# A change to a kernel

A Trainium2 kernel in raw Bass. Each change is traced through the code before it is run; then its result is given, and at the end why.

## The inputs

From the reference program:

~~~python
D_MODEL = 1024
BATCH = 1
SEQ = 256
DEPTH = 1
MIX_WIDTH = D_MODEL
HEAD_DIM = 64
ATTN_WIDTH = MIX_WIDTH // 2
N_ATTN_HEADS = ATTN_WIDTH // HEAD_DIM
CONV_WIDTH = MIX_WIDTH - ATTN_WIDTH
CONV_GROUPS = 8
CONV_KERNEL = 31
MOBA_BLOCK = 256
MOBA_TOPK = 3
Q_CHUNK = 32
N_BUCKETS = 32
MAX_DISTANCE = 1024
FFN_HIDDEN = 2816
FFN_CONV = 3
EPS = 1e-6
NEG = -1e30
kernel_name = "hymba_moba_conformer_convffn_adaln"
_drawn_inputs = setup_inputs
def setup_inputs(seed: int = 0) -> dict:
    key = jax.random.key(seed)
    ks = jax.random.split(key, 20)
    D, F = D_MODEL, FFN_HIDDEN
    n_in = 3 * ATTN_WIDTH + 2 * CONV_WIDTH
    nrm = jax.random.normal
    f32 = jnp.float32
    return {
        "x": nrm(ks[0], (BATCH, SEQ, D), f32),
        "c": nrm(ks[1], (BATCH, D), f32),
        "rel_bias": 0.5 * nrm(ks[2], (N_ATTN_HEADS, N_BUCKETS), f32),
        "ada_w": 0.5 * D ** -0.5 * nrm(ks[3], (DEPTH, D, 6 * D), f32),
        "ada_b": 0.02 * nrm(ks[4], (DEPTH, 6 * D), f32),
        "norm1_g": 1.0 + 0.05 * nrm(ks[5], (DEPTH, D), f32),
        "w_in": D ** -0.5 * nrm(ks[6], (DEPTH, D, n_in), f32),
        "q_norm_g": 1.0 + 0.05 * nrm(ks[7], (DEPTH, HEAD_DIM), f32),
        "k_norm_g": 1.0 + 0.05 * nrm(ks[8], (DEPTH, HEAD_DIM), f32),
        "conv_dw_w": CONV_KERNEL ** -0.5 * nrm(ks[9], (DEPTH, CONV_KERNEL, CONV_WIDTH), f32),
        "conv_dw_b": 0.02 * nrm(ks[10], (DEPTH, CONV_WIDTH), f32),
        "conv_norm_g": 1.0 + 0.05 * nrm(ks[11], (DEPTH, CONV_WIDTH), f32),
        "conv_norm_b": 0.02 * nrm(ks[12], (DEPTH, CONV_WIDTH), f32),
        "w_out": MIX_WIDTH ** -0.5 * nrm(ks[13], (DEPTH, MIX_WIDTH, D), f32),
        "norm2_g": 1.0 + 0.05 * nrm(ks[14], (DEPTH, D), f32),
        "w_up": D ** -0.5 * nrm(ks[15], (DEPTH, D, 2 * F), f32),
        "ffn_dw_w": FFN_CONV ** -0.5 * nrm(ks[16], (DEPTH, FFN_CONV, 2 * F), f32),
        "ffn_dw_b": 0.02 * nrm(ks[17], (DEPTH, 2 * F), f32),
        "w_down": F ** -0.5 * nrm(ks[18], (DEPTH, F, D), f32),
    }
def setup_inputs(seed=0):
    import zlib
    import numpy as np
    out = dict(_drawn_inputs(seed))
    spreads = {}
    factors = {'rel_bias': 2.933,
     'ada_b': 2.775,
     'norm1_g': 6.585,
     'q_norm_g': 8.0,
     'k_norm_g': 8.0,
     'conv_dw_b': 8.0,
     'conv_norm_g': 7.189,
     'conv_norm_b': 29.733,
     'norm2_g': 3.757,
     'ffn_dw_b': 8.0}
    for name, (base, spread) in spreads.items():
        noise = np.random.default_rng([zlib.crc32(name.encode()), seed]).standard_normal(out[name].shape)
        drawn = base * np.exp(spread * noise) if base else spread * noise
        out[name] = __import__('jax').numpy.asarray(drawn.astype(out[name].dtype))
    for name, factor in factors.items():
        out[name] = (out[name] * factor).astype(out[name].dtype)
    return out
~~~

## The kernel

This version passes the check below. Parts that the changes do not touch are left out, as marked.

~~~python
import math
from contextlib import ExitStack
import numpy as np
import concourse.bass as bass
from concourse import mybir
D_MODEL, SEQ = 1024, 256
HEADS, HEAD_DIM = 8, 64
CONV_TAPS, FFN_TAPS = 31, 3
FFN_HIDDEN = 2816
N_BUCKETS, MAX_DISTANCE = 32, 1024
EPS, NEG = 1e-6, -1e30
P = 128
KT = D_MODEL // P
ST = SEQ // P
CT = D_MODEL // 2 // P
FT = FFN_HIDDEN // P
SLOT = 2048
ADA_GROUPS = [(0, 1, 2, 3), (4, 5, 10, 11), (6, 7, 8, 9)]
UP_DOWN = [("up", 0), ("up", 1)]
for _i in range(FT // 2):
    if _i + 1 < FT // 2:
        UP_DOWN += [("up", 2 * _i + 2), ("up", 2 * _i + 3)]
# ... lines 23 to 30 left out
for _s in [("conv", j) for j in range(FIRST, CT)] + [("qk", j) for j in range(CT)] + [("v", 0), ("v", 1)]:
    if _s not in STREAM:
        STREAM.append(_s)
    for _ in range(ADA_AFTER.get(_s, 0)):
# ... lines 35 to 39 left out
OUT_TILES = list(range(KT))
def loads():
# ... lines 42 to 53 left out
    at = order.index(("scale2", 0))
    return order[:at] + ahead + order[at:]
LOADS = loads()
ROWS_USED = {x: n for n, x in enumerate(x for x in LOADS if x[0] in ("ada", "first_half", "scale2"))}
SPLIT = [x for x in STREAM if x[0] != "ada"]
FROM = {x: n for n, x in enumerate(STREAM)}
AT = {x: n for n, x in enumerate(LOADS)}
SP_AT = {x: m for m, x in enumerate(SPLIT)}
# ... lines 62 to 68 left out
COLS = {}
_at = 0
for _name, _n in [("c", KT), ("norm1_g", KT), ("norm2_g", KT), ("sh1_b", KT), ("sc1_b", KT), ("sh2_b", KT),
                  ("sc2_b", KT), ("conv_w", CT * CONV_TAPS), ("conv_b", CT), ("gn_g", CT), ("gn_b", CT),
                  ("ffn_w", 2 * FT * FFN_TAPS), ("ffn_b", 2 * FT), ("q_g", 1), ("k_g", 1)]:
# ... lines 74 to 89 left out
def hymba_layer(nc, stream, x_t, x_rows, cols_in, ada_b_gates, rel_bias, out):
# ... lines 91 to 95 left out
    with ctx:
# ... lines 97 to 100 left out
        bank = [ctx.enter_context(nc.psum_tensor(f"bank{i}", [P, 512], f32)) for i in range(8)]
# ... lines 102 to 106 left out
        act_parts = sb("act_parts", [P, 2 * KT + 1, SEQ], f32r)
        act_hi, act_lo = act_parts[:, 0:2 * KT:2, :], act_parts[:, 1:2 * KT:2, :]
# ... lines 109 to 152 left out
        rms2 = sb("rms2", [P, ST])
        rinv2 = sb("rinv2", [P, ST])
        tmp = qk
        ug = bias[:, 0:4, :].rearrange("p (t g) s -> p t g s", t=2)
        silu_g = bias[:, 4:6, :]
        hid = bias[:, 6:8, :]
        up_sum = glu[:, :, 0:SEQ].rearrange("p (t g) s -> p t g s", t=2)
        out_rows = xmod[:, :, :].rearrange("p (i a) b -> p i (a b)", i=2 * ST)
        hid_hi = sb("hid_hi", [P, 4, SEQ], f32r)
        hid_lo = sb("hid_lo", [P, 4, SEQ], f32r)
        eps = sb("eps", [P, 1])
        spare = sb("spare", [P, 2])
        raw_ready = [sem(f"raw_ready{i}") for i in range(RAW)]
        cols_ready, xt_left, xt_right, x_again = (sem(s) for s in ("cols_ready", "xt_left", "xt_right", "x_again"))
        gates_b_ready, table_ready, table_negated = sem("gates_b_ready"), sem("table_ready"), sem("table_negated")
        rows_filled, rows_stored, bias_ready = sem("rows_filled"), sem("rows_stored"), sem("bias_ready")
        norm1_copied, norm1_turned, norm1_read, norm1_scale = (
            sem(s) for s in ("norm1_copied", "norm1_turned", "norm1_read", "norm1_scale"))
        qk_rs_hi, gn_rs_hi, groups_ready = sem("qk_rs_hi"), sem("gn_rs_hi"), sem("groups_ready")
        pool_step, ones_ready, consts_ready = sem("pool_step"), sem("ones_ready"), sem("consts_ready")
        ada_used, w_used = sem("ada_used"), sem("w_used")
        lo_pool, lo_shared = sem("lo_pool"), sem("lo_shared")
        hi_piece, lo_piece = sem("hi_piece"), sem("lo_piece")
        hi_done, lo_done = sem("hi_done"), sem("lo_done")
        silu_c_ready, xsq_left, xsq_right, ssq_ready, rms_ready = (
            sem(s) for s in ("silu_c_ready", "xsq_left", "xsq_right", "ssq_ready", "rms_ready"))
        mod_rows_ready, mod_cols_ready = sem("mod_rows_ready"), sem("mod_cols_ready")
        mod_cols_read = sem("mod_cols_read")
        gates_turned, g1_ready, gates_stored, gate2_ready = (
            sem(s) for s in ("gates_turned", "g1_ready", "gates_stored", "gate2_ready"))
        sh2_rows, g2_step, g2_summed, g2_rows = (sem(s) for s in ("sh2_rows", "g2_step", "g2_summed", "g2_rows"))
        xn_full, xn_hi, xn_lo, xn_lo_pool = (sem(s) for s in ("xn_full", "xn_hi", "xn_lo", "xn_lo_pool"))
        sig_ready, glu_ready = sem("sig_ready"), sem("glu_ready")
        first_tap, tap = sem("first_tap"), sem("tap")
        qk_raw, qk_sq_ready, qk_ssq, qk_rows_out, qk_rows_turned, qk_std, qk_inverted, qk_turned, qk_rs, qk_bc, qk_normed = (
            sem(s) for s in ("qk_raw", "qk_sq_ready", "qk_ssq", "qk_rows_out", "qk_rows_turned", "qk_std", "qk_inverted", "qk_turned", "qk_rs", "qk_bc", "qk_normed"))
        v_ready, rinv_ready, xhat_ready, mixed = sem("v_ready"), sem("rinv_ready"), sem("xhat_ready"), sem("mixed")
        scores, biased, exped, inverted, weighed, turned, turned_copied, attended, att_hi, att_lo = (
            sem(s) for s in ("scores", "biased", "exped", "inverted", "weighed", "turned", "turned_copied", "attended",
                             "att_hi", "att_lo"))
        gn_mean, gn_centred, gn_sq, gn_ssq, gn_rows_out, gn_rows_turned, gn_std, gn_inverted, gn_turned, gn_rs, gn_bc, gn_scaled, gn_silu, mix_hi, mix_lo = (
            sem(s) for s in ("gn_mean", "gn_centred", "gn_sq", "gn_ssq", "gn_rows_out", "gn_rows_turned", "gn_std", "gn_inverted", "gn_turned", "gn_rs", "gn_bc", "gn_scaled",
                             "gn_silu", "mix_hi", "mix_lo"))
        hi_half, conv_half, tap_zero = sem("hi_half"), sem("conv_half"), sem("tap_zero")
        x2_cols, x2_sq, x2_sum, x2_ssq, x2_std, x2_rs, x2_diag, x2_diag_act, x2_bc, x2_scaled, xn2_hi, xn2_lo, x2_turned, x2_rows = (
            sem(s) for s in ("x2_cols", "x2_sq", "x2_sum", "x2_ssq", "x2_std", "x2_rs", "x2_diag", "x2_diag_act", "x2_bc", "x2_scaled",
                             "xn2_hi", "xn2_lo", "x2_turned", "x2_rows"))
        up_copied, summed, tap2, tap1, tap0, gated, hidden, hid_hi_ready, hid_lo_ready, down_done = (
            sem(s) for s in ("up_copied", "summed", "tap2", "tap1", "tap0", "gated", "hidden", "hid_hi_ready", "hid_lo_ready", "down_done"))
        out_part, out_base, out_ready, stored = sem("out_part"), sem("out_base"), sem("out_ready"), sem("stored")
        def col(name, i=0):
            a, _ = COLS[name]
            return cols[:, a + i:a + i + 1]
        def cols_of(name):
            a, n = COLS[name]
            return cols[:, a:a + n]
        def slot(kind, i):
            return raw[:, AT[kind, i] % RAW, :]
        def arrived(eng, kind, i):
            eng.wait_ge(raw_ready[AT[kind, i] % RAW], ARRIVED[kind, i])
        def low_made(eng, m):
            if m in POOL_LOW:
                eng.wait_ge(lo_pool, POOL_LOW.index(m) + 1)
            else:
                eng.wait_ge(lo_done, DVE_LOW.index(m) + 1)
        def parts(m):
            return w_hi[:, m % PARTS, :], w_lo[:, m % PARTS, :]
        def conv_sum(j):
            return bank[CONV_BANK[j // 2]][:, (j % 2) * SEQ:(j % 2) * SEQ + SEQ]
        POOL_LOWS = 5
        ROWS = [(0, P, P), (P, 384, 0)]
# ... lines 224 to 230 stand in the diff
        def out_sum(n):
            b, half = OUT_AT[n]
            return bank[b][:, half * SEQ:half * SEQ + SEQ]
        def up_of(t, g):
            return up_sum[:, t % 2, g, :] if t in WIDE else bank[UP_BANK[t % 2][g]][:, 0:SEQ]
        block = ctx.enter_context(nc.Block())
        @block.sync
        def _(sp):
            sp.dma_start(xt[:, 0:KT // 2, :], x_t[:, 0:KT // 2, :]).then_inc(xt_left, 16)
            sp.dma_start(xt[:, KT // 2:, :], x_t[:, KT // 2:, :]).then_inc(xt_right, 16)
            sp.dma_start(cols[:, :], cols_in).then_inc(cols_ready, 16)
            for n, (kind, i) in enumerate(LOADS):
                if n >= RAW:
                    k0, i0 = LOADS[n - RAW]
                    if k0 == "gate2":
                        sp.wait_ge(g2_step, 2 * i0 + 2)
                    elif (k0, i0) in ROWS_USED:
                        sp.wait_ge(ada_used, ROWS_USED[k0, i0] + 1)
                    else:
                        low_made(sp, SP_AT[k0, i0])
                if kind == "first_half":
                    halves = [(FROM["ada", KT + i], 0), (FROM["ada", 2 * KT + i], 0)]
                elif kind == "scale2":
                    halves = [(FROM["ada", 2 * KT + 2 * i + h], 1) for h in range(2)]
                elif kind == "gate2":
                    halves = [(FROM["ada", KT + 2 * i + h], 1) for h in range(2)]
                else:
                    halves = []
                    sp.dma_start(raw[:, n % RAW, :], stream[FROM[kind, i]]).then_inc(raw_ready[n % RAW], 16)
                for to, (row, half) in enumerate(halves):
                    sp.dma_start(raw[:, n % RAW, to * D_MODEL:(to + 1) * D_MODEL],
                                 stream[row, :, half * D_MODEL:(half + 1) * D_MODEL]).then_inc(raw_ready[n % RAW], 16)
                if (kind, i) == ("v", 1):
                    sp.wait_ge(rows_stored, 16)
                    sp.dma_start(bias[:, :, :], bass.AP(toeplitz_rows.tensor, 0, [[1, P], [384, HEADS], [1, SEQ]])
                                 ).then_inc(bias_ready, 16)
                if (kind, i) == ("qk", 3):
                    sp.dma_start(gates_b[:, :], ada_b_gates).then_inc(gates_b_ready, 16)
                if (kind, i) == ("up", 0):
                    sp.wait_ge(xn_full, KT)
                    sp.wait_ge(xn_hi, KT)
                    sp.dma_start(xt[:, :, :], x_t).then_inc(x_again, 16)
            for i in range(2 * ST - 1):
                sp.wait_ge(out_ready, i + 1)
                sp.dma_start(out[i // 2, :, (i % 2) * 512:(i % 2) * 512 + 512], out_rows[:, i, :]).then_inc(stored, 16)
            sp.wait_ge(out_ready, 2 * ST)
            sp.dma_start(out[ST - 1, :, 512:768], out_rows[:, 2 * ST - 1, 0:256]).then_inc(stored, 16)
            sp.wait_ge(stored, 16 * (2 * ST + 1))
        @block.gpsimd
        def _(pool):
            step = [0]
            def chained(ins):
                step[0] += 1
                ins.then_inc(pool_step, 1)
                pool.wait_ge(pool_step, step[0])
            chained(nc.gpsimd.memset(eps[:, :], EPS))
            nc.gpsimd.memset(ones[:, :], 1.0).then_inc(ones_ready, 1)
            pool.dma_start(table[:, :], rel_bias).then_inc(table_ready, 16)
            chained(nc.gpsimd.memset(half_mean[:, :], 0.0))
            chained(nc.gpsimd.memset(glu[:, :, 0:CONV_TAPS - 1], 0.0))
            chained(nc.gpsimd.memset(groups[:, :, :], 0.0))
            chained(nc.gpsimd.memset(qk_inv[:, :, :], 0.0))
            chained(nc.gpsimd.memset(gn_inv[:, :, :], 0.0))
            chained(nc.gpsimd.memset(to_group[:, :], 0.0))
            chained(nc.gpsimd.memset(ident[:, :], 0.0))
            chained(nc.gpsimd.memset(pick[:, :], 0.0))
            for q in range(4):
                chained(nc.gpsimd.memset(pick[32 * q:32 * q + 1, :], 1.0))
            for half in range(2):
                rows = slice(64 * half, 64 * half + 64)
                chained(nc.gpsimd.memset(to_group[rows, half:half + 1], 1.0))
# ... lines 302 to 304 left out
            wide = groups[:, :, :].rearrange("p j (a c) -> p j a c", a=2)
            chained(nc.gpsimd.affine_select(out=wide, in_=wide, compare_op=ALU.not_equal, fill=1.0, base=0,
                                            pattern=[[-2, 8], [-1, 2], [0, 64]], channel_multiplier=1))
            nc.gpsimd.affine_select(out=wide, in_=wide, compare_op=ALU.not_equal, fill=1.0, base=-32,
# ... lines 309 to 318 left out
            for k in range(POOL_LOWS):
# ... lines 320 to 323 left out
                nc.gpsimd.tensor_tensor(act_lo[:, k, :], xmod[:, k, :], act_hi[:, k, :].bitcast(f32),
# ... lines 325 to 328 left out
            def split_lo(m, pieces):
                pool.wait_ge(hi_done, m + 1)
                arrived(pool, *SPLIT[m])
                pool.wait_ge(w_used, m - PARTS + 1)
# ... lines 333 to 343 left out
            pool.wait_ge(hi_done, m + 1)
            arrived(pool, *SPLIT[m])
            pool.wait_ge(w_used, m - PARTS + 1)
# ... lines 347 to 356 left out
            pool.wait_ge(hi_done, out1 + 1)
            arrived(pool, *SPLIT[out1])
            pool.wait_ge(w_used, out1 - PARTS + 1)
# ... lines 360 to 362 left out
            pool.wait_ge(w_used, out2 - PARTS + 1)
            pool.wait_ge(weighed, 4)
            split_lo_pieces(out2, 0, SLOT // 2, SLOT // 8)
            pool.wait_ge(hi_done, out2 + 1)
# ... lines 367 to 381 left out
        def _(act):
            def split_hi(m):
# ... lines 384 to 386 left out
                if m >= PARTS:
                    act.wait_ge(w_used, m - PARTS + 1)
                nc.scalar.activation(w_hi[:, m % PARTS, :], slot(*SPLIT[m]), ACT.Copy).then_inc(hi_done, 1)
            def split_hi_half(m, half):
                cut = slice(half * D_MODEL, (half + 1) * D_MODEL)
                arrived(act, *SPLIT[m])
                act.wait_ge(w_used, m - PARTS + 1)
                last = nc.scalar.activation(w_hi[:, m % PARTS, cut], slot(*SPLIT[m])[:, cut], ACT.Copy)
                if half == 1:
                    last.then_inc(hi_done, 1)
# ... lines 397 to 407 left out
            nc.scalar.activation(act_parts[:, 2 * KT, :], gn_inv[:, 0, 0:1].to_broadcast([P, SEQ]), ACT.Copy)
# ... lines 409 to 419 left out
            def xn_high(k):
                act.wait_ge(xhat_ready, k + 1)
                act.wait_ge(norm1_scale, k + 1)
                nc.scalar.activation(act_hi[:, k, :], xt[:, k, :], ACT.Identity, scale=scale[:, 0, k:k + 1],
                                     bias=shift[:, 0, k:k + 1]).then_inc(xn_hi, 1)
            def split_hi_first(m):
                arrived(act, *SPLIT[m])
                nc.scalar.activation(w_hi[:, m, 0:PIECE], slot(*SPLIT[m])[:, 0:PIECE], ACT.Copy).then_inc(hi_piece, 1)
                nc.scalar.activation(w_hi[:, m, PIECE:], slot(*SPLIT[m])[:, PIECE:], ACT.Copy).then_inc(hi_done, 1)
            def first_pair_hi(half):
# ... lines 430 to 432 left out
                if half == 1:
                    last.then_inc(hi_done, 1)
# ... lines 435 to 445 left out
            def conv_gate(j):
                act.wait_ge(w_used, SP_AT["conv", j] + 1)
# ... lines 448 to 456 left out
            def qk_raw_out(j):
                act.wait_ge(w_used, SP_AT["qk", j] + 1)
# ... lines 459 to 483 left out
            def exps(h):
                for t, (a, b, _) in enumerate(ROWS):
# ... lines 486 to 494 left out
            def att_hi_part(j):
                act.wait_ge(attended, j + 1)
                nc.scalar.activation(act_hi[:, j, :], bank[5][:, 0:SEQ], ACT.Copy).then_inc(att_hi, 1)
# ... lines 498 to 515 left out
            def v_out():
                act.wait_ge(w_used, SP_AT["v", 1] + 1)
# ... lines 518 to 561 left out
            split_hi(SP_AT["up", 0])
            nc.scalar.activation(half2[:, 0:1], eps[:, :], ACT.Sqrt)
            split_hi(SP_AT["up", 1])
# ... lines 565 to 572 left out
            for k in range(KT):
                act.wait_ge(x2_scaled, k + 1)
                nc.scalar.activation(act_hi[:, k, :], xmod[:, k, :], ACT.Identity, bias=shift[:, 1, k:k + 1]).then_inc(xn2_hi, 1)
            split_hi(SP_AT["up", 2])
# ... lines 577 to 579 left out
            def up_copy(t):
                act.wait_ge(w_used, SP_AT["up", t] + 1)
                if t >= 3:
                    act.wait_ge(tap0, 2 * (t - 1))
                for g in range(2):
                    nc.scalar.activation(up_sum[:, t % 2, g, :], bank[UP_BANK[t % 2][g]][:, 0:SEQ], ACT.Copy).then_inc(up_copied, 1)
            def tap_two(t):
                if t in WIDE:
                    act.wait_ge(summed, 2 * t)
                else:
                    act.wait_ge(w_used, SP_AT["up", t] + 1)
                if t >= 2:
                    act.wait_ge(hidden, t - 1)
                for g in range(2):
                    nc.scalar.activation(ug[:, t % 2, g, :], up_of(t, g), ACT.Identity,
                                         scale=col("ffn_w", (g * FT + t) * FFN_TAPS + 2),
                                         bias=col("ffn_b", g * FT + t)).then_inc(tap2, 1)
# ... lines 597 to 599 left out
            def hid_high(t):
                act.wait_ge(hidden, t + 1)
                if t >= 4:
                    act.wait_ge(w_used, SP_AT["down", t // 2 - 2] + 1)
                nc.scalar.activation(hid_hi[:, t % 4, :], hid[:, t % 2, :], ACT.Copy).then_inc(hid_hi_ready, 1)
            waiting = []
            m0 = SP_AT["up", 0]
            for m in range(m0 + 1, len(SPLIT)):
                kind, t = SPLIT[m - 1]
                if kind == "up" and t in WIDE:
                    up_copy(t)
                elif kind == "up":
# ... lines 612 to 615 left out
                if kind == "up" and t == FT - 1:
# ... lines 617 to 619 left out
                if kind == "up" and t in WIDE:
                    tap_two(t)
                    waiting.append(t)
                elif kind == "up" and t == 0:
                    gate_silu(t)
                    hid_high(t)
                elif kind == "up":
# ... lines 627 to 630 left out
        def _(dve):
            def split_lo(m):
                if m >= len(SPLIT):
                    return
                dve.wait_ge(hi_done, m + 1)
                arrived(dve, *SPLIT[m])
                if m >= PARTS:
                    dve.wait_ge(w_used, m - PARTS + 1)
# ... lines 639 to 648 left out
            def split_lo_first(m):
# ... lines 650 to 653 left out
                dve.wait_ge(hi_done, m + 1)
                nc.vector.tensor_tensor(w_lo[:, m, PIECE:], slot(*SPLIT[m])[:, PIECE:], w_hi[:, m, PIECE:].bitcast(f32),
                                        ALU.subtract).then_inc(lo_done, 1)
            def xn_low(k):
                dve.wait_ge(xn_full, k + 1)
                dve.wait_ge(xn_hi, k + 1)
                nc.vector.tensor_tensor(act_lo[:, k, :], xmod[:, k, :], act_hi[:, k, :].bitcast(f32),
# ... lines 661 to 705 left out
            def g2_rows_out():
                dve.wait_ge(g2_summed, 1)
                nc.vector.tensor_tensor(gates_b[64:, :], bank[UP_BANK[0][0]][64:, :], gates_b[64:, :], ALU.add).then_inc(g2_rows, 1)
            for k in range(KT):
# ... lines 710 to 720 left out
                elif k == KT - 1:
                    dve.wait_ge(hi_done, FIRST + 1)
# ... lines 723 to 727 left out
            def taps(n):
                for n_tap in range(done_taps[0], min(done_taps[0] + n, len(TAPS))):
# ... lines 730 to 737 left out
                    else:
                        dve.wait_ge(tap, TAPS.index((j, i - 1)) + 1)
# ... lines 740 to 777 left out
            def mix_high(j):
                dve.wait_ge(gn_silu, j + 1)
                nc.vector.tensor_copy(act_hi[:, CT + j, :], xmod[:, CT + j, :]).then_inc(mix_hi, 1)
            def mix_low(j):
                dve.wait_ge(mix_hi, j + 1)
                nc.vector.tensor_tensor(act_lo[:, CT + j, :], xmod[:, CT + j, :], act_hi[:, CT + j, :].bitcast(f32),
                                        ALU.subtract).then_inc(mix_lo, 1)
            def qk_normalise(j):
                dve.wait_ge(qk_bc, j + 1)
                dve.wait_ge(qk_raw, j + 1)
                for part, gain in enumerate((q_gain[:, :], col("k_g"))):
# ... lines 789 to 797 left out
            def add_bias(h):
# ... lines 799 to 801 left out
                for t, (a, b, c) in enumerate(ROWS):
# ... lines 803 to 805 left out
            def weigh(h):
# ... lines 807 to 809 left out
                for t, (a, b, _) in enumerate(ROWS):
# ... lines 811 to 813 left out
            def att_lo_part(j):
                dve.wait_ge(att_hi, j + 1)
                nc.vector.tensor_tensor(act_lo[:, j, :], bank[5][:, 0:SEQ], act_hi[:, j, :].bitcast(f32),
# ... lines 817 to 879 left out
            split_lo(SP_AT["up", 0])
# ... lines 881 to 888 left out
            m, cut = SP_AT["up", 1], slice(0, SHARED_K * 2 * P)
            dve.wait_ge(hi_done, m + 1)
            arrived(dve, "up", 1)
            dve.wait_ge(w_used, m - PARTS + 1)
            nc.vector.tensor_tensor(w_lo[:, m % PARTS, cut], slot("up", 1)[:, cut], w_hi[:, m % PARTS, cut].bitcast(f32),
# ... lines 894 to 902 left out
            def xn2_low(k):
                dve.wait_ge(x2_scaled, k + 1)
                dve.wait_ge(xn2_hi, k + 1)
                nc.vector.scalar_tensor_tensor(act_lo[:, k, :], xmod[:, k, :], shift[:, 1, k:k + 1],
                                               act_hi[:, k, :].bitcast(f32), ALU.add, ALU.subtract).then_inc(xn2_lo, 1)
# ... lines 908 to 913 left out
            nc.vector.tensor_tensor(w_lo[:, m % PARTS, cut], slot("up", 1)[:, cut], w_hi[:, m % PARTS, cut].bitcast(f32),
                                    ALU.subtract).then_inc(lo_done, 1)
            def sum_up(t):
                for g in range(2):
                    dve.wait_ge(up_copied, 2 * (t - 1) + g + 1)
                    nc.vector.tensor_tensor(up_sum[:, t % 2, g, :], up_sum[:, t % 2, g, :],
                                            bank[UP_BANK[t % 2][g]][:, SEQ:2 * SEQ], ALU.add).then_inc(summed, 1)
            def earlier_taps(t):
                for g in range(2):
                    dve.wait_ge(tap2, 2 * t + g + 1)
                    nc.vector.scalar_tensor_tensor(ug[:, t % 2, g, 1:], up_of(t, g)[:, 0:SEQ - 1],
                                                   col("ffn_w", (g * FT + t) * FFN_TAPS + 1), ug[:, t % 2, g, 1:],
                                                   ALU.mult, ALU.add).then_inc(tap1, 1)
                for g in range(2):
                    dve.wait_ge(tap1, 2 * t + g + 1)
                    nc.vector.scalar_tensor_tensor(ug[:, t % 2, g, 2:], up_of(t, g)[:, 0:SEQ - 2],
                                                   col("ffn_w", (g * FT + t) * FFN_TAPS), ug[:, t % 2, g, 2:],
# ... lines 931 to 937 left out
            def hid_low(t):
                dve.wait_ge(hid_hi_ready, t + 1)
                if t >= 4:
                    dve.wait_ge(w_used, SP_AT["down", t // 2 - 2] + 1)
                nc.vector.tensor_tensor(hid_lo[:, t % 4, :], hid[:, t % 2, :], hid_hi[:, t % 4, :].bitcast(f32),
                                        ALU.subtract).then_inc(hid_lo_ready, 1)
            waiting, lows = [], [SP_AT["up", 2]]
# ... lines 945 to 948 left out
            m0 = SP_AT["up", 0]
            lows_until(m0 + 2)
            for m in range(m0 + 1, len(SPLIT)):
                kind, t = SPLIT[m - 1]
                if kind == "up" and t in WIDE:
                    sum_up(t)
                elif kind == "up":
# ... lines 956 to 958 left out
                if kind == "up" and t == FT - 1:
                    gate_hidden(t)
                lows_until(m + 2 if m > SP_AT["down", FT // 2 - 3] else m + 1)
# ... lines 962 to 965 left out
                if kind == "up" and t in WIDE:
                    earlier_taps(t)
                    waiting.append(t)
                elif kind == "up" and t == 0:
                    gate_hidden(t)
                    hid_low(t)
                elif kind == "up":
# ... lines 973 to 979 left out
            dve.wait_ge(w_used, SP_AT["down", LAST_DOWN - 2] + 1)
# ... lines 981 to 992 left out
            for h, a in enumerate((512, 768)):
# ... lines 994 to 1001 left out
        def _(pe):
# ... lines 1003 to 1007 left out
            def weights(m, a, n):
                hi, lo = parts(m)
                return hi[:, a:a + n], lo[:, a:a + n]
            def acts(k, a, n):
                return act_hi[:, k, a:a + n], act_lo[:, k, a:a + n]
            def ready(m):
                low_made(pe, m)
                pe.wait_ge(hi_done, m + 1)
            def late_row(kind, i):
                arrived(pe, kind, i)
                to = bank[2] if kind == "first_half" else bank[7]
                if (kind, i) == ("scale2", 0):
                    pe.wait_ge(tap, PAIR_TAPS[0])
                for q in range(4):
                    k = i if kind == "first_half" else 2 * i + q // 2
                    last = nc.tensor.matmul(to[32 * q:32 * q + 32, :], silu_c[:, k:k + 1].to_broadcast([P, 32]),
                                            slot(kind, i)[:, 512 * q:512 * q + 512], start=(i == 0),
                                            stop=(i == (KT if kind == "first_half" else KT // 2) - 1))
                last.then_inc(ada_used, 1)
            late_rows = [x for x in LOADS if x[0] in ("first_half", "scale2")]
            def late_ada(n):
                for _ in range(n):
                    late_row(*late_rows.pop(0))
            def turn_mod_rows(to):
                for j in range(4):
                    last = nc.tensor.transpose(bank[to][:, j * P:(j + 1) * P], mod_rows[:, j * P:(j + 1) * P], ident[:, :])
                last.then_inc(mod_cols_ready, 1)
            def keep_clock(n, to):
                for _ in range(n):
                    nc.tensor.transpose(bank[to][:, 0:P], ident[:, :], ident[:, :])
            pe.wait_ge(ones_ready, 1)
            for _ in range(8):
                nc.tensor.matmul(bank[3][:, 0:P], ones[:, :], ones[:, :], start=True, stop=True)
            for k in range(KT):
                pe.wait_ge(xsq_left if k < KT // 2 else xsq_right, 1)
                last = nc.tensor.matmul(bank[7][:, 0:SEQ], ones[:, :], xmod[:, k, :], start=(k == 0), stop=(k == KT - 1))
            last.then_inc(ssq_ready, 1)
            def ada_rows(k):
                arrived(pe, "ada", k)
                if k >= 2:
                    pe.wait_ge(norm1_copied, k - 1)
                for i in range(2):
                    for q in range(4):
                        kk = 2 * q + i
                        last = nc.tensor.matmul(bank[2 + k % 2][32 * q:32 * q + 32, 0:2 * P],
                                                silu_c[:, kk:kk + 1].to_broadcast([P, 32]),
                                                slot("ada", k)[:, 2 * P * kk:2 * P * (kk + 1)], start=(i == 0), stop=(i == 1))
                last.then_inc(ada_used, 1)
            def ada_columns(k):
                pe.wait_ge(norm1_copied, k + 1)
                if k == 1:
                    pe.wait_ge(rms_ready, 1)
                if k >= 2:
                    pe.wait_ge(norm1_read, k - 1)
                for g in range(2):
                    a = (2 * (k % 2) + g) * P
                    last = nc.tensor.matmul(bank[6 + k % 2][:, 2 * k + g:2 * k + g + 1], mod_rows[:, a:a + P], pick[:, :],
                                            start=True, stop=True)
                last.then_inc(norm1_turned, 1)
            def first_products(k, tiles=range(FIRST)):
                pe.wait_ge(xn_hi, k + 1)
                if k < POOL_LOWS:
                    pe.wait_ge(xn_lo_pool, k + 1)
                else:
                    pe.wait_ge(xn_lo, k - POOL_LOWS + 1)
                for m in tiles:
                    if k == 0:
                        pe.wait_ge(lo_piece, m + 1)
                        pe.wait_ge(hi_piece, m + 1)
                    elif k == 2:
                        ready(m)
                    for c in range(2):
                        last = product(bank[m + 4 * c][:, c * SEQ:(c + 1) * SEQ], weights(m, k * 2 * P + c * P, P),
                                       acts(k, 0, SEQ), k == 0, k == KT - 1)
                    if k == KT - 1:
                        last.then_inc(w_used, 1)
            pe.wait_ge(silu_c_ready, 1)
            pe.wait_ge(consts_ready, 1)
            ada_rows(0)
            ada_columns(0)
            keep_clock(16, 5)
# ... lines 1089 to 1099 stand in the diff
            ada_columns(3)
            first_products(1, (1,))
            ada_rows(4)
            first_products(2, (1,))
            ada_columns(4)
            for k in range(5, KT):
                ada_rows(k)
                first_products(k - 2, (0,))
                ada_columns(k)
                first_products(k - 2, (1,))
            first_products(KT - 2)
            first_products(KT - 1)
            def pair(m, to):
                for c in range(2):
                    for k in range(KT):
                        last = product(bank[to][:, c * SEQ:(c + 1) * SEQ], weights(m, k * 2 * P + c * P, P),
                                       acts(k, 0, SEQ), k == 0, k == KT - 1)
                last.then_inc(w_used, 1)
            def conv_pair(j):
                m = SP_AT["conv", j]
                pe.wait_ge(hi_done, m + 1)
                pe.wait_ge(conv_half, j - FIRST + 1)
                if j == FIRST:
                    pe.wait_ge(norm1_copied, KT)
                else:
                    pe.wait_ge(glu_ready, FIRST)
                for k in range(KT):
                    if k == KT // 2:
                        ready(m)
                    for c in range(2):
                        last = product(bank[PAIR_BANK[j][c]][:, c * SEQ:(c + 1) * SEQ], weights(m, k * 2 * P + c * P, P),
                                       acts(k, 0, SEQ), k == 0, k == KT - 1)
                last.then_inc(w_used, 1)
            for j in range(FIRST, CT):
                conv_pair(j)
                late_ada(ADA_AFTER.get(("conv", j), 0))
            def qk_squares():
                pe.wait_ge(gn_centred, 1)
                for j in range(CT):
                    pe.wait_ge(qk_sq_ready, j + 1)
                    last = nc.tensor.matmul(bank[6][32 * j:32 * j + 32, :], to_group[:, :], qk_sq[:, j, :],
                                            start=True, stop=True)
                last.then_inc(qk_ssq, 1)
            def qk_rows_turn():
                pe.wait_ge(qk_rows_out, 1)
                for t in range(ST):
                    for part in range(2):
                        a = part * SEQ + t * P
                        last = nc.tensor.transpose(bank[6][:, (2 * t + part) * P:(2 * t + part + 1) * P],
                                                   qk_rows[:, a:a + P], ident[:, :])
                last.then_inc(qk_rows_turned, 1)
            def qk_turn():
                pe.wait_ge(qk_inverted, 1)
                for t in range(ST):
                    last = nc.tensor.transpose(bank[6][0:48, SEQ + t * P:SEQ + (t + 1) * P],
                                               qk_inv[:, t, 0:48], ident[:, :])
                last.then_inc(qk_turned, 1)
            def gn_means(g):
                pe.wait_ge(tap, PAIR_TAPS[g])
                for c in range(2):
                    last = nc.tensor.matmul(bank[GN_BANK[g]][:, c * SEQ:(c + 1) * SEQ], half_mean[:, :],
                                            conv[:, 2 * g + c, :], start=True, stop=True)
                last.then_inc(gn_mean, 1)
            for j in range(CT):
                m = SP_AT["qk", j]
                ready(m)
                if j == 0:
                    pe.wait_ge(glu_ready, 1)
                elif j == 1:
                    pe.wait_ge(glu_ready, CT)
                else:
                    pe.wait_ge(qk_sq_ready, j - 1)
# ... lines 1172 to 1210 left out
            def v_half(i, t, ks=range(KT // 2)):
                m = SP_AT["v", i]
                ready(m)
                for k in ks:
                    kk = i * KT // 2 + k
                    last = product(bank[4 + t][:, :], acts(kk, t * P, P), weights(m, k * 512, 512),
                                   kk == 0, kk == KT - 1)
                return last
            def pair_scores(p):
# ... lines 1220 to 1222 left out
                for t, (a, b, _) in enumerate(ROWS):
# ... lines 1224 to 1266 left out
            def out_product(i, n):
                wh, wl = weights(SP_AT["out", i // 2], (i % 2) * D_MODEL + n * P, P)
                xh, xl = acts(OUT_TILES[i], 0, SEQ)
                if i == 0 and n < 6 and n % 2 == 0:
                    nc.tensor.matmul(bank[OUT_AT[n][0]][:, :], wh, act_parts[:, 0::2 * KT, :], start=True, stop=False)
                else:
                    nc.tensor.matmul(out_sum(n), wh, xh, start=(i == 0 and n >= 6), stop=False)
                nc.tensor.matmul(out_sum(n), wh, xl, start=False, stop=False)
                return nc.tensor.matmul(out_sum(n), wl, xh, start=False,
# ... lines 1276 to 1281 left out
            v_half(0, 1).then_inc(w_used, 1)
# ... lines 1283 to 1293 left out
            v_half(1, 1).then_inc(w_used, 1)
            gn_turn()
            head_turn(0)
            head_turn(1)
            late_ada(1)
            pair_scores(1)
            gn_spread(0)
            pe.wait_ge(v_ready, ST)
            pair_values(0)
            late_ada(2)
            head_turn(2)
            head_turn(3)
            late_ada(1)
            pair_scores(2)
            pair_values(1)
            gn_spread(1)
            out_part(0, tiles_b)
            out_part(1, tiles_b)
            head_turn(4)
            head_turn(5)
            out_part(0, range(0, 2))
            pair_scores(3)
            out_part(0, range(2, 4))
            pair_values(2)
            out_part(1, tiles_a).then_inc(w_used, 1)
            head_turn(6)
            head_turn(7)
            out_part(2, tiles_a)
            pe.wait_ge(turned_copied, HEADS)
            turn_mod_rows(0)
            pair_values(3)
            out_part(2, tiles_b)
            out_part(3, tiles_a)
            out_part(3, tiles_b).then_inc(w_used, 1)
            out_part(4, range(KT))
            out_part(5, range(KT)).then_inc(w_used, 1)
            ready(SP_AT["out", 3])
            pe.wait_ge(mix_lo, CT)
            def last_products(tiles):
                for n in tiles:
                    out_product(6, n)
                    last = out_product(7, n)
                    if n in (1, 3, 5, 6, 7):
                        last.then_inc(mixed, 1)
            def x2_squares(n):
                for t in range(ST):
                    last = nc.tensor.matmul(bank[5][:, 2 * t:2 * t + 2], xmod[:, n, t * P:(t + 1) * P], ones[:, 0:2],
                                            start=False, stop=(n == KT - 1 and t == ST - 1))
                return last
            def turn_x2(tiles):
                for n in tiles:
                    for t in range(ST):
                        last = nc.tensor.transpose(bank[2 * t + n // 4][:, (n % 4) * P:(n % 4 + 1) * P],
                                                   xt[:, n, t * P:(t + 1) * P], ident[:, :])
                return last
            last_products(range(KT - 1))
            pe.wait_ge(att_lo, CT)
            nc.tensor.matmul(bank[5][:, 0:2 * ST], ones[:, :], to_group[:, 2:2 + 2 * ST], start=True, stop=False)
            last_products((KT - 1,))
            nc.tensor.transpose(bank[0][:, 0:P], ident[:, :], ident[:, :]).then_inc(w_used, 1)
            for n in range(5, KT - 1):
                pe.wait_ge(x2_sq, n + 1)
                x2_squares(n)
            pe.wait_ge(x2_sum, 4)
            x2_squares(0)
            pe.wait_ge(x2_sq, KT)
            x2_squares(KT - 1).then_inc(x2_ssq, 1)
            pe.wait_ge(mod_cols_read, 3)
            pe.wait_ge(x2_cols, KT)
            turn_x2(range(4))
            pe.wait_ge(x2_diag, 1)
            nc.tensor.matmul(bank[5][:, SEQ:SEQ + P], ones[:, :], diag[:, 0, :], start=True, stop=True)
            pe.wait_ge(x2_diag_act, 1)
# ... lines 1367 to 1384 stand in the diff
                return nc.tensor.matmul(o[:, 0:SEQ], wl, act_hi[:, k, :], start=False, stop=last)
            def up_second():
                m = SP_AT["up", 1]
                pe.wait_ge(hi_done, m + 1)
                pe.wait_ge(lo_shared, 1)
                pe.wait_ge(x2_scaled, KT)
                for g in range(2):
# ... lines 1392 to 1398 stand in the diff
                ready(m)
                if t == 2:
                    pe.wait_ge(tap0, 2)
                else:
                    pe.wait_ge(summed, 2 * (t - 2))
                if t == 2 * G2_SUM_AT + 4:
                    pe.wait_ge(g2_rows, 1)
                for g in range(2):
                    b = bank[UP_BANK[t % 2][g]]
                    for k in range(KT):
                        if t in WIDE:
                            last = wide_product(b, k, weights(m, k * 2 * P + g * P, P), k == 0, k == KT - 1)
                        else:
                            last = product(b[:, 0:SEQ], weights(m, k * 2 * P + g * P, P), acts(k, 0, SEQ), k == 0, k == KT - 1)
                last.then_inc(w_used, 1)
            def g2_sum():
                pe.wait_ge(g2_step, KT)
                pe.wait_ge(summed, 2 * (2 * G2_SUM_AT + 2))
                for q in range(2):
                    last = nc.tensor.matmul(bank[UP_BANK[0][0]][64 + 32 * q:96 + 32 * q, :], ones[:, 0:32],
                                            g2_part[:, 512 * q:512 * q + 512], start=True, stop=True)
                last.then_inc(g2_summed, 1)
            def down(i):
                m = SP_AT["down", i]
                if i == G2_SUM_AT:
                    g2_sum()
                ready(m)
                if i == 0:
                    pe.wait_ge(x2_rows, 2 * ST)
                pe.wait_ge(hid_lo_ready, 2 * i + 2)
                pe.wait_ge(hid_hi_ready, 2 * i + 2)
                for f in range(2):
                    for b in range(2 * ST):
                        last = down_product(bank[b][:, :], i, f, b, 0, 512, i == 0 and f == 0,
                                            i == LAST_DOWN - 2 and f == 1 and b == 2 * ST - 1)
                last.then_inc(w_used, 1)
            def down_product(o, i, f, b, begin, end, first, closes):
                t, n = b // 2, b % 2
                place = (2 * i + f) % 4
                h = (hid_hi[:, place, t * P:(t + 1) * P], hid_lo[:, place, t * P:(t + 1) * P])
                return product(o, h, weights(SP_AT["down", i], f * D_MODEL + n * 512 + begin, end - begin), first, closes)
            def hidden_ready(i, f):
                pe.wait_ge(hid_lo_ready, 2 * i + f + 1)
                pe.wait_ge(hid_hi_ready, 2 * i + f + 1)
            def last_downs():
                one, two = LAST_DOWN - 1, LAST_DOWN
                ready(SP_AT["down", one])
                hidden_ready(one, 1)
                for b in range(2 * ST - 1):
                    for f in range(2):
                        down_product(bank[b][:, :], one, f, b, 0, 512, False, False)
                ready(SP_AT["down", two])
                for b in range(2 * ST - 1):
                    for f in range(2):
                        hidden_ready(two, f)
                        last = down_product(bank[b][:, :], two, f, b, 0, 512, False, f == 1)
                    last.then_inc(down_done, 1)
                for h in range(2):
                    o = bank[LAST_BANK[h]][:, 0:256]
                    for i in (one, two):
                        for f in range(2):
                            last = down_product(o, i, f, 2 * ST - 1, 256 * h, 256 * h + 256, i == one and f == 0, i == two and f == 1)
                    last.then_inc(down_done, 1)
            up_first()
            up_second()
            for kind, i in UP_DOWN[2:]:
                if kind == "up":
                    up(i)
                elif i < LAST_DOWN - 1:
                    down(i)
            last_downs()
def _layout(x, c, rel_bias, ada_w, ada_b, norm1_g, w_in, q_norm_g, k_norm_g, conv_dw_w, conv_dw_b, conv_norm_g,
# ... lines 1471 to 1484 left out
    for g, chunks in list(enumerate(ADA_GROUPS))[1:]:
        for k in range(KT):
            slots["ada", g * KT + k] = ada[k][:, list(chunks)].reshape(P, SLOT)
    for j, s in enumerate(pairs(w_in, 16, 12, CT)):
        slots["conv", j] = s
    for j, s in enumerate(pairs(w_in, 0, 4, CT)):
# ... lines 1491 to 1497 left out
    for t, s in enumerate(pairs(a["w_up"][0], 0, FT, FT)):
        slots["up", t] = s
    wd = a["w_down"][0].reshape(FT // 2, 2, P, D_MODEL)
    for i in range(FT // 2):
# ... lines 1502 to 1504 left out
    parts = {
# ... lines 1506 to 1509 left out
        "ffn_w": a["ffn_dw_w"][0].reshape(FFN_TAPS, 2 * FT, P).transpose(2, 1, 0).reshape(P, -1),
# ... lines 1511 to 1536 left out
~~~

## The check

Each version is built for the chip and then run in the instruction-level simulator with its race detector on. The run must end, and the outputs must be finite and agree with the reference within bounds. A version can fail by a data race, a semaphore race, a deadlock, NaN or inf, wrong values, a read of memory that it has not written, or a refusal by the build. The simulator fills memory that was never written with NaN and refuses most reads of bytes that still belong to an earlier tile.

## Change 1, to the kernel above

~~~diff
--- before.py
+++ after.py
@@ -224,7 +224,7 @@
         GN_BANK = (6, 3)
         OUT_AT = ((4, 0), (4, 1), (3, 0), (3, 1), (2, 0), (2, 1), (7, 0), (6, 0))
         UP_BANK = ((4, 7), (5, 6))
-        WIDE = range(1, FT - 1)
+        WIDE, AHEAD = range(1, FT - 1), (2, 4, 6)
         LAST_DOWN, LAST_BANK = FT // 2 - 1, (4, 7)
         PAIRS = HEADS // 2
         TURN_BANK = 0
@@ -1089,11 +1089,9 @@
             ada_rows(1)
             first_products(0, (0,))
             ada_columns(1)
-            keep_clock(6, 5)
             ada_rows(2)
             ada_columns(2)
             first_products(1, (0,))
-            keep_clock(8, 5)
             first_products(2, (0,))
             ada_rows(3)
             first_products(0, (1,))
@@ -1367,18 +1365,30 @@
             nc.tensor.matmul(bank[5][:, SEQ + P:2 * SEQ], ones[:, :], diag[:, 1, :], start=True, stop=True).then_inc(x2_bc, 1)
             turn_x2(range(4, KT)).then_inc(x2_turned, 1)
             def up_first():
-                m = SP_AT["up", 0]
+                m, m2 = SP_AT["up", 0], SP_AT["up", 1]
                 ready(m)
+                pe.wait_ge(hi_done, m2 + 1)
+                def high(k):
+                    pe.wait_ge(xn2_hi, k + 1)
+                    for g, (wh, wl) in enumerate(weights(m, k * 2 * P + g * P, P) for g in range(2)):
+                        nc.tensor.matmul(bank[UP_BANK[0][g]][:, 0:SEQ], wh, act_hi[:, k, :], start=(k == 0), stop=False)
+                        nc.tensor.matmul(bank[UP_BANK[0][g]][:, 0:SEQ], wl, act_hi[:, k, :], start=False, stop=False)
+                def low(k):
+                    pe.wait_ge(xn2_lo, k + 1)
+                    for g in range(2):
+                        last = nc.tensor.matmul(bank[UP_BANK[0][g]][:, 0:SEQ], weights(m, k * 2 * P + g * P, P)[0],
+                                                act_lo[:, k, :], start=False, stop=(k == KT - 1))
+                    return last
                 for k in range(KT):
-                    wide, (xh, xl) = [weights(m, k * 2 * P + g * P, P) for g in range(2)], acts(k, 0, SEQ)
-                    pe.wait_ge(xn2_hi, k + 1)
-                    for g, (wh, wl) in enumerate(wide):
-                        nc.tensor.matmul(bank[UP_BANK[0][g]][:, 0:SEQ], wh, xh, start=(k == 0), stop=False)
-                        nc.tensor.matmul(bank[UP_BANK[0][g]][:, 0:SEQ], wl, xh, start=False, stop=False)
-                    pe.wait_ge(xn2_lo, k + 1)
-                    for g, (wh, wl) in enumerate(wide):
-                        last = nc.tensor.matmul(bank[UP_BANK[0][g]][:, 0:SEQ], wh, xl, start=False, stop=(k == KT - 1))
-                last.then_inc(w_used, 1)
+                    high(k)
+                    if k >= 1:
+                        low(k - 1)
+                    if k in AHEAD:
+                        wide_high(AHEAD.index(k))
+                low(KT - 1).then_inc(w_used, 1)
+            def wide_high(k):
+                wh, _ = weights(SP_AT["up", 1], k * 2 * P + P, P)
+                nc.tensor.matmul(bank[UP_BANK[1][1]][:, :], wh, act_parts[:, 2 * k:2 * k + 2, :], start=(k == 0), stop=False)
             def wide_product(o, k, wide, first, last):
                 wh, wl = wide
                 nc.tensor.matmul(o[:, :], wh, act_parts[:, 2 * k:2 * k + 2, :], start=first, stop=False)
@@ -1392,7 +1402,11 @@
                     for k in range(KT):
                         if g == 0 and k == SHARED_K:
                             ready(m)
-                        last = wide_product(bank[UP_BANK[1][g]], k, weights(m, k * 2 * P + g * P, P), k == 0, k == KT - 1)
+                        wh, wl = weights(m, k * 2 * P + g * P, P)
+                        if g == 1 and k < len(AHEAD):
+                            nc.tensor.matmul(bank[UP_BANK[1][1]][:, 0:SEQ], wl, act_hi[:, k, :], start=False, stop=False)
+                        else:
+                            last = wide_product(bank[UP_BANK[1][g]], k, (wh, wl), k == 0, k == KT - 1)
                 last.then_inc(w_used, 1)
             def up(t):
                 m = SP_AT["up", t]
~~~

### Trace

1. Hunks in order.
 - Hunk 1 adds the tuple `AHEAD = (2, 4, 6)`; `WIDE` keeps its value.
 - Hunk 2 removes `keep_clock(6, 5)` and `keep_clock(8, 5)`, transposes of `ident` into bank 5, columns 0:128.
 - Hunk 3 rewrites `up_first`. It adds a wait on `hi_done` for up 1, issues each low product one trip late into banks 4 and 7, and calls the new `wide_high`, which writes all 512 columns of bank 6 from `w_hi` of up 1 and `act_parts`.
 - Hunk 4 changes `up_second`: for g = 1 and k = 0, 1, 2 only the `wl` × `act_hi` product is issued.

2. Names. `AHEAD` is bound in the enclosing function before the block, so the closures see it. `wide_high` is defined after `up_first`, but `up_first()` is called at the end, after both exist. In `high`, the generator `weights(m, k * 2 * P + g * P, P) for g in range(2)` has its own `g`, and `enumerate` gives the loop the same 0, 1. `low` returns its g = 1 matmul, so `low(KT - 1).then_inc(w_used, 1)` has an instruction to attach to.

3. Hunk 2: does something depend on the removed transposes? They carried no wait and no increment. Bank 5 is next used by `first_products(0, (1,))`: with m = 1, c = 1 it writes `bank[5][:, 256:512]`, with the group's first product at k == 0. The neighbours `ada_columns(1)`, `ada_rows(2)` and `ada_columns(2)` keep their own waits on `norm1_copied`, `rms_ready` and `norm1_read`. `ada_rows(2)` writes bank 2 again after `norm1_copied` ≥ 1, which is inside `ada_rows`. Columns 0:128 of bank 5 are still written by `keep_clock(16, 5)`, so no bytes become unwritten either. What goes is warm-clock time only.

4. The added wait: can `pe.wait_ge(hi_done, m2 + 1)` hang? ACT issues `split_hi(SP_AT["up", 1])` before the loop that increments `xn2_hi`, on one strict FIFO queue. The old `up_first` already waited for `xn2_hi`, so PE already depended on that split being passed. The split waits for `w_used` ≥ m2 - PARTS + 1. Before `up_first`, PE has incremented `w_used` through the last out tile, to m0 = m2 - 1. That suffices for PARTS ≥ 2, and the first two tiles are held at indices 0 and 1 together (`w_hi[:, m, ...]` in `split_hi_first`, with no modulo). No new cycle arises there.

   Between the split and `xn2_hi`, ACT lines 565 to 572 are left out. They precede the first `xn2_hi` and so already had to finish without any product of `up_first`.

5. `up_first` by hand.
 - k = 0: `high(0)` waits `xn2_hi` ≥ 1, writes banks 4 and 7 with start, adds `wl`. No low product.
 - k = 1: `high(1)`, then `low(0)` after `xn2_lo` ≥ 1.
 - k = 2: `high(2)`, `low(1)` after `xn2_lo` ≥ 2, then `wide_high(0)`.
 - k = 4: `low(3)` after `xn2_lo` ≥ 4, then `wide_high(1)`.
 - k = 6: `low(5)` after `xn2_lo` ≥ 6, then `wide_high(2)`.
 - k = 7: `high(7)`, `low(6)`, then `low(7)` with stop and the increment.

   All eight k receive hi·hi, lo·hi and hi·lo in both banks once. The start matmul is the first into each of these banks, and stop is on the last.

6. Could `w_used` now fire too early or count wrongly? It fires once, on the g = 1 matmul of `low(7)`, the last issued matmul of the tile. The Trainium skill's TensorE page states that matmuls complete in program order, so the bank 4 products and the `wide_high` matmuls are done as well. `tap_two(0)` and the reuse of the up 0 weight place wait on this count, unchanged at m + 1.

7. Does `wide_high` read finished operands? `wide_high(0)` reads `act_parts[:, 0:2, :]`, the high and low of k = 0; `wide_high(2)` reads rows 4 and 5, that is k = 2. The views `act_hi = act_parts[:, 0:2*KT:2]` and `act_lo = act_parts[:, 1:2*KT:2]` confirm the places. `xn2_hi` is incremented by ACT in order of k. `xn2_lo` is incremented by `xn2_low(k)`, whose calls sit in left-out lines 908 to 913; at the time of use its count is 2, 4 and 6 against the 1, 2 and 3 needed, assuming ascending calls, which the `low(k)` waits require as well.

   The weights are `weights(SP_AT["up", 1], k * 2 * P + P, P)[0]`, columns for g = 1, from `w_hi` alone. ACT writes that whole row in one activation that increments `hi_done`, so m2 + 1 covers it. `w_lo` of up 1, which may still be half made, is not read by any matmul here.

8. Is bank 6 free? This is the serious one: formerly the first write to bank 6 followed `pe.wait_ge(x2_scaled, KT)`, and now it comes before. Who still reads bank 6? Its last contents are `out_sum(7)`, since `OUT_AT[7] = (6, 0)`; the qk rows, `GN_BANK[0]` and `ada_columns` uses are earlier, and PE itself has already overwritten the bank for tile 7.

   The reader of tile 7 is the step that makes x2, counted by `x2_cols`; its code is left out. PE waits `x2_cols` ≥ KT before `turn_x2(range(4))`, ahead of `up_first`, and needs `x2_sq` ≥ KT as well. `up_first` itself already overwrites banks 4 and 7, which hold output tiles 0, 1 and 6, under that same count. So `x2_cols` ≥ 8 covers tile 7.

   The wait on `x2_scaled` serves bank 5: the `diag` broadcasts are written to columns 256 to 511 there and announced by `x2_bc`. `wide_high` leaves bank 5 alone. The x2 transposes lie in banks 0 to 3 (`2 * t + n // 4`), so their readers do not meet bank 6. No conflicting access to bank 6 is visible among the printed lines.

9. Accumulation in bank 6. `wide_high(0)` has start over all 512 columns and clears and writes the bank. `wide_high(1)` and `wide_high(2)` add. Between them only banks 4 and 7 are touched, and a start there clears another bank's bits only within that bank.

   In `up_second`, g = 0 fills bank 5 with all eight wide products; `ready(m)` at k == `SHARED_K` guards the rest of `w_lo`. Then for g = 1, k = 0 to 2 add `wl` × `act_hi` into columns 0:256 with start False, and k = 3 to 7 call `wide_product` with first False. At k = 7 stop is true. Each k thus receives the wide high product once and the `wl` product once, as `wide_product`'s two matmuls would give. No second start wipes the first three. `last` ends on k = 7 of g = 1, so `w_used` for up 1 is right.

10. Could `w_lo` for g = 1, k < 3 be unwritten in `up_second`? The g = 0 pass runs `ready(m)` before reaching g = 1, which means all of `w_lo`. Also `lo_shared` ≥ 1 was waited for. Closed by order on PE.

11. Operand legality. The moving operand `act_parts[:, 2 * k:2 * k + 2, :]` is 512 elements and fp32r, the form `wide_product` uses, and the output is one 2 KiB bank. The 256-column products have the forms that `up_first` had before.

12. Weighing. The riskiest new access is the early write of bank 6 by `wide_high(0)`, closed by `pe.wait_ge(x2_cols, KT)` before `turn_x2`. The remaining doubt rests on left-out readers of bank 6 between the x2 step and up 1. Sums are complete, waits are met and no cycle appears, so the forecast is that the check will be passed.

Verdict before the run: it passes the check (chance of passing: 91 in 100).

### Result

The version passed the check. It also gave the right result on a Trainium2 chip.

## Why change 1 passed

A near version failed with a data race:

~~~text
PsumBankConflict: PSUM bank conflict (core 0): PE WRITE(bank5) and the earlier DVE READ(bank5) both use PSUM bank 5, partitions 0-31, and nothing orders them: the earlier instruction is DVE instruction #293 and engine PE is only synchronized with DVE instructions through #290.
[cut]
~~~

From that version to this one:

~~~diff
--- before.py
+++ after.py
@@ -1385,9 +1385,9 @@
                         low(k - 1)
                     if k in AHEAD:
-                        wide_high(k - AHEAD[0])
+                        wide_high(AHEAD.index(k))
                 low(KT - 1).then_inc(w_used, 1)
             def wide_high(k):
-                wh, _ = weights(SP_AT["up", 1], k * 2 * P, P)
-                nc.tensor.matmul(bank[UP_BANK[1][0]][:, :], wh, act_parts[:, 2 * k:2 * k + 2, :], start=(k == 0), stop=False)
+                wh, _ = weights(SP_AT["up", 1], k * 2 * P + P, P)
+                nc.tensor.matmul(bank[UP_BANK[1][1]][:, :], wh, act_parts[:, 2 * k:2 * k + 2, :], start=(k == 0), stop=False)
             def wide_product(o, k, wide, first, last):
                 wh, wl = wide
@@ -1404,6 +1404,6 @@
                             ready(m)
                         wh, wl = weights(m, k * 2 * P + g * P, P)
-                        if g == 0 and k < len(AHEAD):
-                            nc.tensor.matmul(bank[UP_BANK[1][0]][:, 0:SEQ], wl, act_hi[:, k, :], start=False, stop=False)
+                        if g == 1 and k < len(AHEAD):
+                            nc.tensor.matmul(bank[UP_BANK[1][1]][:, 0:SEQ], wl, act_hi[:, k, :], start=False, stop=False)
                         else:
                             last = wide_product(bank[UP_BANK[1][g]], k, (wh, wl), k == 0, k == KT - 1)
~~~

The easiest place to break was the early write in `wide_high`: it now comes before `pe.wait_ge(x2_scaled, KT)` in `up_second`, so its bank must have no pending reader. It writes `bank[UP_BANK[1][1]]`, bank 6. That bank last held output tile 7 (`OUT_AT` entry `(6, 0)`), and `pe.wait_ge(x2_cols, KT)` precedes `up_first`. The code that reads tile 7 is left out, so this cover is likely, and the clean run agrees.

The near version wrote `bank[UP_BANK[1][0]]`, bank 5. The `diag` matmuls had just put their broadcasts into columns 256 to 511 there. At its first call, k = 2, PE had waited only for `xn2_hi` 3 and `xn2_lo` 2. DVE was likely still reading the broadcast for later `x2_scaled` steps. The message agrees: DVE #293 reads bank 5, and PE is synchronized only through #290.

The deciding rule is in the message and on the PSUM page: two engines on one bank and quadrant need an order, even at different columns.

The near version's `wide_high(k - AHEAD[0])` also gave 0, 2, 4, while `up_second` omitted the high product for 0, 1, 2. Product 1 would be missing and product 4 doubled (not run). `AHEAD.index(k)` gives 0, 1, 2.

The trace in hindsight. Step 8 decided it: `x2_scaled` guards bank 5, and bank 6 is released by `x2_cols`. The near run supports the first half; the second rested on left-out readers of tile 7, and the clean run settles that doubt for the simulator. Steps 5, 7 and 9 recount correctly: the early high products are 0, 1 and 2, issued after `xn2_lo` 2, 4 and 6, and each is added once. Step 7 assumed ascending `xn2_low` calls from left-out lines; step 4 rested on an unprinted `PARTS` and on unseen ACT lines. The pass settles that the added `hi_done` wait does not hang.

To carry over. When a matmul is hoisted above a wait, list which PSUM bank that wait was protecting and find the last reader of the bank the hoisted matmul writes. Check also that the indices issued early are exactly those omitted later.
